# Start-up of the fused attention and convolution kernel: modulation-vector reduction in three column parts, adaLN weight staging, early x tiles and the first feature-major tile

A Trainium2 kernel in raw Bass for eight cores, reviewed for correctness before it was run.

## The reference

~~~python
import jax, jax.numpy as jnp
from jax import lax
import numpy as np
D_MODEL = 2048
BATCH = 1
SEQ = 16384
DEPTH = 1
HEAD_DIM = 128
HEADS_PER_GROUP = 8
DILATION_GROUPS = ((128, 1), (512, 4), (2048, 16))
N_GROUPS = len(DILATION_GROUPS)
N_QKV_HEADS = N_GROUPS * HEADS_PER_GROUP
ATTN_QKV_WIDTH = N_QKV_HEADS * HEAD_DIM
ATTN_OUT_WIDTH = HEADS_PER_GROUP * HEAD_DIM
ROT_DIM = HEAD_DIM // 4
ROPE_THETA = 500000.0
CONV_WIDTH = D_MODEL
CONV_K = 3
EPS = 1e-6
SPLIT_SIZES = (ATTN_QKV_WIDTH, ATTN_QKV_WIDTH, ATTN_QKV_WIDTH, ATTN_OUT_WIDTH,
               CONV_WIDTH, CONV_WIDTH, CONV_WIDTH, CONV_WIDTH,
               D_MODEL, D_MODEL)
PROJ_WIDTH = sum(SPLIT_SIZES)
SPLIT_POINTS = tuple(int(s) for s in np.cumsum(SPLIT_SIZES)[:-1])
NEG_INF = -1e30
kernel_name = "hybrid_dilated_attn_shortconv_gated_merge"
def rms_norm(x, g):
    xf = x.astype(jnp.float32)
    y = xf * lax.rsqrt(jnp.mean(xf * xf, axis=-1, keepdims=True) + EPS)
    return (y * g.astype(jnp.float32)).astype(x.dtype)
def rope_tables(positions, dtype):
    inv_freq = ROPE_THETA ** (-jnp.arange(0, ROT_DIM, 2, dtype=jnp.float32) / ROT_DIM)
    ang = positions.astype(jnp.float32)[..., None] * inv_freq
    return jnp.cos(ang)[:, :, None, :].astype(dtype), jnp.sin(ang)[:, :, None, :].astype(dtype)
def apply_partial_rope(t, cos, sin):
    half = ROT_DIM // 2
    t1, t2, rest = t[..., :half], t[..., half:ROT_DIM], t[..., ROT_DIM:]
    return jnp.concatenate([t1 * cos - t2 * sin, t1 * sin + t2 * cos, rest], axis=-1)
def dilated_window_attention(q, k, v, dilation, w_sub):
    B, S, H, Dh = q.shape
    span = dilation * w_sub
    Sp = ((S + span - 1) // span) * span
    L = Sp // dilation
    nb = L // w_sub
    def to_sub(t):
        t = jnp.pad(t, ((0, 0), (0, Sp - S), (0, 0), (0, 0)))
        t = t.reshape(B, L, dilation, H, Dh).transpose(0, 3, 2, 1, 4)
        return t.reshape(B, H, dilation, nb, w_sub, Dh)
    def with_prev(t):
        prev = jnp.pad(t[:, :, :, :-1], ((0, 0), (0, 0), (0, 0), (1, 0), (0, 0), (0, 0)))
        return jnp.concatenate([prev, t], axis=4)
    qs = to_sub(q)
    kk = with_prev(to_sub(k))
    vv = with_prev(to_sub(v))
    scores = jnp.einsum('bhrnqd,bhrnkd->bhrnqk', qs, kk).astype(jnp.float32) * (Dh ** -0.5)
    qi = jnp.arange(w_sub)[:, None]
    ki = jnp.arange(2 * w_sub)[None, :]
    dist = qi + w_sub - ki
    band = (dist >= 0) & (dist <= w_sub)
    first = (jnp.arange(nb)[:, None, None] > 0) | (ki[None] >= w_sub)
    mask = band[None] & first
    scores = jnp.where(mask, scores, NEG_INF)
    lse = jax.nn.logsumexp(scores, axis=-1)
    p = jnp.exp(scores - lse[..., None])
    out = jnp.einsum('bhrnqk,bhrnkd->bhrnqd', p, vv.astype(jnp.float32))
    out = out.reshape(B, H, dilation, L, Dh).transpose(0, 3, 2, 1, 4).reshape(B, Sp, H, Dh)[:, :S]
    lse = lse.reshape(B, H, dilation, L).transpose(0, 3, 2, 1).reshape(B, Sp, H)[:, :S]
    return out, lse
def causal_depthwise_conv(u, w):
    return lax.conv_general_dilated(
        u, w[:, None, :].astype(u.dtype), window_strides=(1,), padding=[(CONV_K - 1, 0)],
        dimension_numbers=('NWC', 'WIO', 'NWC'), feature_group_count=u.shape[-1])
def setup_inputs(seed: int = 0) -> dict:
    key = jax.random.key(seed)
    ks = jax.random.split(key, 13)
    f32 = jnp.float32
    x = jax.random.normal(ks[0], (BATCH, SEQ, D_MODEL), f32)
    c = jax.random.normal(ks[1], (BATCH, D_MODEL), f32)
    offset = jax.random.randint(ks[2], (BATCH, 1), 0, 1024, dtype=jnp.int32)
    positions = (jnp.arange(SEQ, dtype=jnp.int32)[None, :] + offset).astype(jnp.int32)
    g_pre = 1.0 + 0.05 * jax.random.normal(ks[3], (DEPTH, D_MODEL), f32)
    w_ada = 0.5 * D_MODEL ** -0.5 * jax.random.normal(ks[4], (DEPTH, D_MODEL, 3 * D_MODEL), f32)
    b_ada = 0.02 * jax.random.normal(ks[5], (DEPTH, 3 * D_MODEL), f32)
    w_in = D_MODEL ** -0.5 * jax.random.normal(ks[6], (DEPTH, D_MODEL, PROJ_WIDTH), f32)
    conv_w = CONV_K ** -0.5 * jax.random.normal(ks[7], (DEPTH, CONV_K, CONV_WIDTH), f32)
    w_attn_o = ATTN_OUT_WIDTH ** -0.5 * jax.random.normal(ks[8], (DEPTH, ATTN_OUT_WIDTH, D_MODEL), f32)
    w_conv_o = CONV_WIDTH ** -0.5 * jax.random.normal(ks[9], (DEPTH, CONV_WIDTH, D_MODEL), f32)
    w_o = D_MODEL ** -0.5 * jax.random.normal(ks[10], (DEPTH, D_MODEL, D_MODEL), f32)
    g_post = 1.0 + 0.05 * jax.random.normal(ks[11], (DEPTH, D_MODEL), f32)
    return {"x": x, "c": c, "positions": positions, "g_pre": g_pre, "w_ada": w_ada,
            "b_ada": b_ada, "w_in": w_in, "conv_w": conv_w, "w_attn_o": w_attn_o,
            "w_conv_o": w_conv_o, "w_o": w_o, "g_post": g_post}
def reference(x, c, positions, g_pre, w_ada, b_ada, w_in, conv_w, w_attn_o, w_conv_o, w_o, g_post):
    B, S, _ = x.shape
    cos, sin = rope_tables(positions, x.dtype)
    for l in range(DEPTH):
        mod = (c @ w_ada[l] + b_ada[l])[:, None, :]
        shift, scale, gate = jnp.split(mod, 3, axis=-1)
        h = rms_norm(x, g_pre[l]) * (1.0 + scale) + shift
        proj = h @ w_in[l]
        q, k, v, z_attn, cb, cc, cx, z_conv, g_attn, g_conv = jnp.split(proj, SPLIT_POINTS, axis=-1)
        q = apply_partial_rope(q.reshape(B, S, N_QKV_HEADS, HEAD_DIM), cos, sin)
        k = apply_partial_rope(k.reshape(B, S, N_QKV_HEADS, HEAD_DIM), cos, sin)
        q = q.reshape(B, S, N_GROUPS, HEADS_PER_GROUP, HEAD_DIM)
        k = k.reshape(B, S, N_GROUPS, HEADS_PER_GROUP, HEAD_DIM)
        v = v.reshape(B, S, N_GROUPS, HEADS_PER_GROUP, HEAD_DIM)
        outs, lses = [], []
        for g, (window, dilation) in enumerate(DILATION_GROUPS):
            o_g, lse_g = dilated_window_attention(q[:, :, g], k[:, :, g], v[:, :, g],
                                                  dilation, window // dilation)
            outs.append(o_g)
            lses.append(lse_g)
        alpha = jax.nn.softmax(jnp.stack(lses, axis=0), axis=0)
        o = jnp.sum(alpha[..., None] * jnp.stack(outs, axis=0), axis=0)
        o = o.astype(x.dtype).reshape(B, S, ATTN_OUT_WIDTH)
        y_attn = (o * jax.nn.silu(z_attn)) @ w_attn_o[l]
        u = causal_depthwise_conv(cc * cx, conv_w[l])
        y_conv = (cb * u * jax.nn.silu(z_conv)) @ w_conv_o[l]
        merged = jax.nn.sigmoid(g_attn) * y_attn + jax.nn.sigmoid(g_conv) * y_conv
        y = merged @ w_o[l]
        x = x + gate * rms_norm(y, g_post[l])
    return x
~~~

## The kernel before

This version passed the check below.

Parts that the change does not touch are left out, as marked.

~~~python
from contextlib import ExitStack
import numpy as np
import concourse.bass as bass
import concourse.mybir as mybir
from concourse.bass_utils import run_bass_kernel_spmd
F32 = mybir.dt.float32
BF16 = mybir.dt.bfloat16
I32 = mybir.dt.int32
U8 = mybir.dt.uint8
AF = mybir.ActivationFunctionType
ALU = mybir.AluOpType
ESZ = {F32: 4, BF16: 2, I32: 4, U8: 1}
NCORES = 8
D = 2048
SEQ = 16384
TOK = SEQ // NCORES
HALO = 2048
KC = D // 128
EPS = 1e-6
CELL = 256
ENGS = ("pe", "act", "dve", "pool", "sp")
SBUF_BYTES = 207 * 1024
# ... lines 23 to 26 left out
class Buf:
    def __init__(self, S, lo, shape, dtype, parts=128):
        self.S, self.lo, self.shape, self.dtype, self.parts = S, lo, list(shape), dtype, parts
        self.esz = ESZ[dtype]
# ... lines 31 to 68 left out
class Sched:
    def __init__(self, nc, stack, sbuf_bytes, n_dma_sems=12):
# ... lines 71 to 73 left out
        for e in ENGS:
            self.sems[e] = stack.enter_context(nc.semaphore("s_" + e))
# ... lines 76 to 81 left out
        for q in ("sp", "pool", "act"):
            for i in range(n_dma_sems):
                self.sems[("d", q, i)] = stack.enter_context(nc.semaphore("s_dma_%s%d" % (q, i)))
# ... lines 85 to 89 left out
        self.arena = stack.enter_context(nc.sbuf_tensor("arena", [128, sbuf_bytes], U8))
        self.psum = [stack.enter_context(nc.psum_tensor("pb%d" % i, [128, 512], F32)) for i in range(8)]
        self.sbuf_bytes = sbuf_bytes
        self.rr = {}
    def buf(self, lo, shape, dtype, parts=128):
        b = Buf(self, lo, shape, dtype, parts)
        assert b.hi <= self.sbuf_bytes, "arena overflow"
        return b
    def ps(self, bank, dtype=F32, parts=128, cols=None):
        t = self.psum[bank]
        ap = t[0:parts, :]
# ... lines 101 to 105 left out
    def cells(self, n):
        lo = len(self.cw["v"])
        self.cw["v"] += [None] * n
        self.cr["v"] += [dict() for _ in range(n)]
        return [View(None, "v", lo + i, lo + i + 1) for i in range(n)]
    def bank(self, pool):
        i = self.rr.get(pool, 0)
        self.rr[pool] = (i + 1) % len(pool)
        return pool[i]
# ... lines 115 to 118 left out
    def _deps(self, eng, reads, writes):
        need = {}
        def add(tok):
            if tok is None:
                return
            k, val = tok
            if k == "pe" and eng == "pe":
                return
            if need.get(k, 0) < val:
                need[k] = val
        for v in reads:
            cw, cr = self.cw[v.space], self.cr[v.space]
            for c in self._cells(v):
                add(cw[c])
                if v.space == "ps":
                    for k, val in cr[c].items():
                        if k != eng:
                            add((k, val))
        for v in writes:
            cw, cr = self.cw[v.space], self.cr[v.space]
            for c in self._cells(v):
                add(cw[c])
                for k, val in cr[c].items():
                    add((k, val))
        kn = self.known[eng]
        waits = []
        for k, val in need.items():
            if kn.get(k, 0) >= val:
                continue
            kn[k] = val
            waits.append((k, val))
        return waits
    def _record(self, tok, reads, writes):
# ... lines 152 to 156 left out
        for v in writes:
            cw, cr = self.cw[v.space], self.cr[v.space]
            for c in self._cells(v):
                cw[c] = tok
                cr[c] = {}
    def op(self, eng, fn, reads=(), writes=(), signal=True):
        waits = self._deps(eng, reads, writes)
        tok = (eng, self.cnt[eng] + 1)
        if signal:
            self.cnt[eng] += 1
            self.pending[eng] = False
        else:
            self.pending[eng] = True
        self._record(tok, reads, writes)
        self.ops[eng].append((waits, fn, ("inc", eng) if signal else None))
        return tok
    def dma(self, queue, out, in_, reads=(), writes=(), **kw):
# ... lines 174 to 177 left out
        sk = ("d", queue, i)
        if self.dma_val[(queue, i)] > 0 and kn.get(sk, 0) < self.dma_val[(queue, i)]:
            kn[sk] = self.dma_val[(queue, i)]
            waits.append((sk, self.dma_val[(queue, i)]))
# ... lines 182 to 188 left out
    def wait_tokens(self, eng, toks):
        kn = self.known[eng]
        waits = []
        for k, val in toks:
            if kn.get(k, 0) < val:
                kn[k] = val
                waits.append((k, val))
        if waits:
            self.ops[eng].append((waits, None, None))
    def replay(self, block):
# ... lines 199 to 215 left out
        def _(e):
            run(e, self.ops["pe"])
        @block.scalar
        def _(e):
# ... lines 220 to 229 left out
CF_GPRE = 0
CF_BADA = 16
CF_C = 48
CF_CONVW = 64
CF_INVF = 112
CF_ONE = 113
CF_HV = 114
CF_EPS = 115
NCF = 116
GEN = (0, 1, 2, 3)
HIB = (4, 5, 6, 7)
ALLB = (0, 1, 2, 3, 4, 5, 6, 7)
SBK = (4, 5)
PTB = 6
OBK = 7
GROUPS = (1, 0, 2)
HG = (128, 512, 2048)
B_Q, B_K, B_V, B_Z, B_CV, B_GA, B_GC, B_CO, B_WO = 0, 24, 48, 72, 80, 144, 160, 176, 192
NBLK = 208
KB = 1024
# ... lines 250 to 266 left out
def build_program():
    nc = bass.Bass("TRN2", target_bir_lowering=False)
    xin = nc.dram_tensor("xin", [HALO + TOK, D], F32, kind="ExternalInput").ap()
    pos_d = nc.dram_tensor("pos32", [128, HALO + TOK], I32, kind="ExternalInput").ap()
    cf_d = nc.dram_tensor("cstf", [128, NCF], F32, kind="ExternalInput").ap()
    id_d = nc.dram_tensor("ident", [128, 128], F32, kind="ExternalInput").ap()
    mk_d = nc.dram_tensor("masks", [128, 1024], F32, kind="ExternalInput").ap()
    bg_d = nc.dram_tensor("bgate", [1, D], F32, kind="ExternalInput").ap()
    gp_d = nc.dram_tensor("gpost", [128, D], F32, kind="ExternalInput").ap()
    wada_d = nc.dram_tensor("wada", [KC, 128, 3 * D], F32, kind="ExternalInput").ap()
    w_d = nc.dram_tensor("wblk", [NBLK, 128, KC * 128], F32, kind="ExternalInput").ap()
    wao_d = nc.dram_tensor("wao", [16, 128, 8 * 128], F32, kind="ExternalInput").ap()
    out_d = nc.dram_tensor("out", [TOK, D], F32, kind="ExternalOutput").ap()
    q_d = [nc.dram_tensor("qs%d" % g, [1024, TOK], BF16).ap() for g in range(3)]
    k_d = [nc.dram_tensor("ks%d" % g, [1024, TOK], BF16).ap() for g in range(3)]
    kh_d = [nc.dram_tensor("kh%d" % g, [1024, HG[g]], BF16).ap() for g in range(3)]
    v_d = [nc.dram_tensor("vs%d" % g, [TOK, 1024], BF16).ap() for g in range(3)]
    vh_d = [nc.dram_tensor("vh%d" % g, [HG[g], 1024], BF16).ap() for g in range(3)]
    o_d = [nc.dram_tensor("os%d" % g, [TOK, 1024], F32).ap() for g in range(3)]
    md_d = [nc.dram_tensor("md%d" % g, [TOK, 16], F32).ap() for g in range(3)]
    gg_d = nc.dram_tensor("ggs", [128, D], F32).ap()
    with ExitStack() as st:
        S = Sched(nc, st, SBUF_BYTES)
        top = [0]
        def small(shape, dtype, parts=128):
            lo = top[0]
            n = int(np.prod(shape)) * ESZ[dtype]
            top[0] = (lo + n + CELL - 1) // CELL * CELL
            return S.buf(lo, shape, dtype, parts)
        cf = small([NCF], F32)
        identB = small([128], BF16)
        msk = small([1024], BF16)
        onesF = small([128], F32)
        modv = small([32], F32)
        modraw = small([32], F32)
        hT_h2 = small([KC, 2], BF16)
        pcarry = small([16, 2], F32)
        cch = small([2], F32)
        negm = [small([4], F32) for _ in range(2)]
        HT0 = 5 * KB
        assert top[0] <= HT0, top[0]
        RG0 = HT0 + 64 * KB
        GC0 = RG0 + 32 * KB
        MI0 = GC0 + 32 * KB
        MISC = SBUF_BYTES - MI0
        class Region:
            def __init__(self, lo, size):
                self.p, self.end = lo, lo + size
            def buf(self, shape, dtype, parts=128):
                lo = (self.p + CELL - 1) // CELL * CELL
                self.p = lo + int(np.prod(shape)) * ESZ[dtype]
                assert self.p <= self.end, "region overflow by %d" % (self.p - self.end)
                return S.buf(lo, shape, dtype, parts)
        O = [S.buf(HT0 + 16 * KB * i, [KC, 512], BF16) for i in range(4)]
        H3b = S.buf(GC0 + 16 * KB, [KC, 512], BF16)
        TB = [O[0], O[1], O[0], H3b, O[2], O[1], O[0], O[3]]
        OT = TB[4:]
        slotF = [S.buf(RG0 + 4 * KB * i, [KC, 128], BF16) for i in range(16)]
        slotT = [S.buf(RG0 + 4 * KB * i, [4, 512], BF16) for i in range(16)]
        slotF += [S.buf(O[3].lo + 4 * KB * i, [KC, 128], BF16) for i in range(4)]
        slotT += [S.buf(O[3].lo + 4 * KB * i, [4, 512], BF16) for i in range(4)]
        r1 = Region(MI0, MISC)
        xt = [r1.buf([D], F32) for _ in range(2)]
        xh = [r1.buf([D], BF16) for _ in range(8)]
        kst1 = [r1.buf([512], BF16) for _ in range(6)]
        stat = [r1.buf([8], F32) for _ in range(4)]
        r1 = Region(MI0 + 55 * KB, MISC - 55 * KB)
        t1 = (r1.buf([512], F32), r1.buf([512], F32))
        t0 = (r1.buf([512], F32), r1.buf([512], F32))
        tabH = [t0, t1]
        vst1 = [r1.buf([512], BF16) for _ in range(3)]
        rt1 = [r1.buf([512], F32) for _ in range(4)]
        wadab = [S.buf(HT0 + 16 * KB + 8 * KB * i, [2048], F32) for i in range(6)]
        acc = S.buf(xh[4].lo, [4096], F32)
        assert acc.hi <= xh[7].hi
        cosO = S.buf(GC0, [TOK], F32)
        sinO = S.buf(GC0 + 8 * KB, [TOK], F32)
        ra = Region(MI0, MISC)
        ua = []
        for i in range(2):
            ua.append(dict(q=ra.buf([TOK], BF16), kO=ra.buf([TOK], BF16), vO=ra.buf([16, 128], BF16)))
        smb = [ra.buf([512], F32) for _ in range(2)]
        pb_ = [ra.buf([256], BF16) for _ in range(8)]
        ptb = [ra.buf([1024], BF16) for _ in range(2)]
        ost = [ra.buf([4, 128], F32) for _ in range(2)]
        md_sb = [ra.buf([16, 8, 2], F32) for _ in range(3)]
        ra_small = ra.p
        for i in range(2):
            ua[i].update(kH=ra.buf([TOK], BF16), vH=ra.buf([16, 128], BF16))
        kst2 = [S.buf(ua[0]["kH"].lo + 4 * KB * i, [TOK], BF16) for i in range(3)]
        kst3 = [S.buf(GC0 + 16 * KB + 4 * KB * i, [TOK], BF16) for i in range(3)]
        khn = S.buf(GC0 + 28 * KB, [TOK], BF16)
        khs = [ra.buf([512], BF16) for _ in range(2)]
        vhs = [ra.buf([4, 128], BF16) for _ in range(2)]
        vst2 = [ra.buf([512], BF16) for _ in range(3)]
        rt2 = [ra.buf([512], F32) for _ in range(4)]
        assert kst2[2].hi <= t1[0].lo and khs[0].lo >= t1[1].hi and vst2[0].lo == vst1[0].lo and rt2[0].lo == rt1[0].lo
        rg = Region(MI0, 40 * KB)
        gw = [rg.buf([D], F32) for _ in range(2)]
        gacc = rg.buf([D], F32)
        gpb = rg.buf([D], F32)
        brow = rg.buf([D], F32, parts=1)
        assert rg.p <= md_sb[0].lo
        assert rg.p <= kst2[0].lo
        CV0 = SBUF_BYTES - 12544
        aT = S.buf(CV0 - 16 * KB, [8, 1024], BF16)
        rc = Region(CV0, 12544)
        ccs = [rc.buf([512], F32) for _ in range(2)]
        szc = ccs
        pbuf = rc.buf([1026], F32)
        ubuf = rc.buf([1024], F32)
        sg = [S.buf(CV0 + 2 * KB * i, [512], F32) for i in range(4)]
        assert ua[1]["vH"].hi <= CV0
        gcT = S.buf(GC0, [KC, 1024], BF16)
        mT = [S.buf(MI0, [KC, 1024], BF16), S.buf(HT0 + 16 * KB, [KC, 1024], BF16)]
        def comb_bufs(base, size):
            r = Region(base, size)
# ... lines 384 to 387 left out
        CB = [comb_bufs(MI0, aT.lo - MI0), comb_bufs(HT0 + 16 * KB, 32 * KB)]
        yb = [None] * 6
        yb[0:4] = [S.buf(HT0 + x * KB, [D], F32) for x in (0, 8, 48, 56)]
        ry = Region(MI0 + 32 * KB, MISC - 32 * KB)
        yb[4:6] = [ry.buf([D], F32) for _ in range(2)]
        xo = [ry.buf([D], F32) for _ in range(2)]
# ... lines 394 to 408 left out
        NU = len(units)
# ... lines 410 to 415 left out
        issued = set()
        def w_issue(u, j):
            if u >= NU or (u, j) in issued:
                return
            issued.add((u, j))
            b = units[u][j]
            dst = slotF[unit_slot(u) + j]
            if isinstance(b, tuple):
                S.dma("pool", dst.ap[:, 0:8, :], wao_d[b[1]].rearrange("p (a b) -> p a b", a=8), writes=[dst.all()])
            else:
                S.dma("pool", dst.ap, w_d[b].rearrange("p (a b) -> p a b", a=KC), writes=[dst.all()])
        def w_done(u, j):
            if u in (2, 3):
                return
            nxt = u + 4 if u < 2 else u + 2
            if nxt < NU - 2:
                w_issue(nxt, j)
        ucur = [0]
        def next_unit(first):
# ... lines 435 to 437 left out
            return u
        def feat(u, j, rhs, n=512, nk=KC, pool=GEN):
            wb = slotF[unit_slot(u) + j]
            pv = S.ps(S.bank(pool), cols=(0, n))
            for kc in range(nk):
                r = rhs(kc)
                S.op("pe", lambda e, kc=kc, r=r: e.matmul(pv.ap, lhsT=wb.ap[:, kc, :], rhs=r.ap,
                                                          start=(kc == 0), stop=(kc == nk - 1)),
                     reads=[wb.v(kc), r], writes=[pv], signal=(kc == nk - 1))
            return pv
        def tokm(u, lhs, pool=GEN):
            s0 = unit_slot(u)
            pv = S.ps(S.bank(pool))
            for kc in range(KC):
                lv = lhs(kc)
                rv = slotT[s0 + kc // 4].v(kc % 4)
                S.op("pe", lambda e, kc=kc, lv=lv, rv=rv: e.matmul(pv.ap, lhsT=lv.ap, rhs=rv.ap,
                                                                  start=(kc == 0), stop=(kc == KC - 1)),
                     reads=[lv, rv], writes=[pv], signal=(kc == KC - 1))
            return pv
        def act_copy(dst, src):
            S.op("act", lambda e: e.copy(out=dst.ap, in_=src.ap), reads=[src], writes=[dst])
        def dve_copy(dst, src):
            S.op("dve", lambda e: e.tensor_copy(out=dst.ap, in_=src.ap), reads=[src], writes=[dst])
        def dve_tt(dst, a, b, op, extra=()):
            S.op("dve", lambda e: e.tensor_tensor(out=dst.ap, in0=a.ap, in1=b.ap, op=op), reads=[a, b] + list(extra), writes=[dst])
        def sub(v, ap):
            return View(ap, v.space, v.lo, v.hi)
        S.dma("sp", cf.ap, cf_d, writes=[cf.all()])
        S.dma("pool", identB.ap, id_d, writes=[identB.all()])
        S.dma("pool", msk.ap, mk_d, writes=[msk.all()])
        S.op("dve", lambda e: e.memset(onesF.ap, 1.0), writes=[onesF.all()])
        def xload(k):
            x_ = xt[k % 2]
            S.dma("sp", x_.ap, xin[128 * k:128 * k + 128, :], writes=[x_.all()])
        def xnorm(k):
            T, i = divmod(k, 4)
            x_ = xt[k % 2]
            s_ = stat[i]
            xh_ = xh[(T % 2) * 4 + i]
            S.op("act", lambda e: e.activation(out=xh_.ap, in_=x_.ap, func=AF.Square, accum_out=s_.ap[:, 0:1]),
                 reads=[x_.all()], writes=[xh_.all(), s_.all()])
            S.op("act", lambda e: e.activation(out=s_.ap[:, 2:3], in_=s_.ap[:, 0:1], func=AF.Sqrt, scale=1.0 / D,
                                               bias=cf.ap[:, CF_EPS:CF_EPS + 1]), reads=[s_.all(), cf.all()], writes=[s_.all()])
            S.op("dve", lambda e: e.reciprocal(out=s_.ap[:, 3:4], in_=s_.ap[:, 2:3]), reads=[s_.all()], writes=[s_.all()])
            S.op("dve", lambda e: e.tensor_scalar(out=xh_.ap, in0=x_.ap, scalar1=s_.ap[:, 3:4], scalar2=None, op0=ALU.mult),
                 reads=[x_.all(), s_.all()], writes=[xh_.all()])
        def prep_tr(T, p, bank):
            pb = S.ps(bank, BF16)
            for q in range(2):
                kc = 2 * p + q
                for i in range(4):
                    xh_ = xh[(T % 2) * 4 + i]
                    o = q * 512 + i * 128
                    S.op("pe", lambda e, xh_=xh_, kc=kc, o=o: e.transpose(out=pb.ap[:, o:o + 128], in_=xh_.ap[:, kc * 128:(kc + 1) * 128],
                                                                        identity=identB.ap),
                         reads=[xh_.v((kc * 128, kc * 128 + 128)), identB.all()], writes=[pb], signal=(q == 1 and i == 3))
            return pb
        def prep_ev(T, p, pb, dstb):
            for q in range(2):
                kc = 2 * p + q
                dst = dstb.v(kc)
                src = pb.ap[:, q * 512:q * 512 + 512]
                if p % 2 == 0:
                    S.op("act", lambda e, kc=kc, dst=dst, src=src: e.activation(
                        out=dst.ap, in_=src, func=AF.Identity, scale=modv.ap[:, kc:kc + 1], bias=modv.ap[:, 16 + kc:17 + kc]),
                        reads=[pb, modv.all()], writes=[dst])
                else:
                    S.op("dve", lambda e, kc=kc, dst=dst, src=src: e.tensor_scalar(
                        out=dst.ap, in0=src, scalar1=modv.ap[:, kc:kc + 1], scalar2=modv.ap[:, 16 + kc:17 + kc],
                        op0=ALU.mult, op1=ALU.add), reads=[pb, modv.all()], writes=[dst])
        events = {}
        etick = [0]
        def at(n, fn):
            events.setdefault(n, []).append(fn)
        def sub_tick():
            for fn in events.pop(etick[0], ()):
                fn()
            etick[0] += 1
        def plan_prep():
            for k in range(4, 32):
                n = (5 * (k - 4)) // 2
                at(n, lambda k=k: xnorm(k))
                if k + 2 < 32:
                    at(n + 1, lambda k=k: xload(k + 2))
            for T in range(1, 8):
                for p in range(8):
                    at(10 * (T - 1) + 8 + p, lambda T=T, p=p: prep_ev(T, p, prep_tr(T, p, S.bank(HIB)), TB[T]))
        def rope_tab(pos_ap, sv, cv, kv):
            inv2pi = float(np.float32(1.0 / (2.0 * np.pi)))
            MAGIC = 12582912.0
            C1 = 6.28125
            C2 = float(np.float32(2.0 * np.pi - 6.28125))
            PI_LO = 3.1415925
            S.dma("pool", sv.ap, pos_ap, writes=[sv])
            S.op("dve", lambda e: e.tensor_scalar(out=sv.ap, in0=sv.ap, scalar1=cf.ap[:, CF_INVF:CF_INVF + 1], scalar2=None, op0=ALU.mult),
                 reads=[sv, cf.all()], writes=[sv])
            S.op("dve", lambda e: e.tensor_scalar(out=kv.ap, in0=sv.ap, scalar1=inv2pi, scalar2=MAGIC, op0=ALU.mult, op1=ALU.add),
                 reads=[sv], writes=[kv])
            S.op("dve", lambda e: e.tensor_scalar(out=kv.ap, in0=kv.ap, scalar1=MAGIC, scalar2=None, op0=ALU.subtract),
                 reads=[kv], writes=[kv])
            for Cc in (C1, C2):
                S.op("dve", lambda e, Cc=Cc: e.scalar_tensor_tensor(out=sv.ap, in0=kv.ap, scalar=-Cc, in1=sv.ap, op0=ALU.mult, op1=ALU.add),
                     reads=[kv, sv], writes=[sv])
            S.op("dve", lambda e: e.tensor_scalar(out=sv.ap, in0=sv.ap, scalar1=PI_LO, scalar2=-PI_LO, op0=ALU.min, op1=ALU.max),
                 reads=[sv], writes=[sv])
            S.op("act", lambda e: e.activation(out=cv.ap, in_=sv.ap, func=AF.Sin, scale=0.5), reads=[sv], writes=[cv])
            S.op("act", lambda e: e.activation(out=sv.ap, in_=sv.ap, func=AF.Sin), reads=[sv], writes=[sv])
            S.op("dve", lambda e: e.tensor_tensor(out=cv.ap, in0=cv.ap, in1=cv.ap, op=ALU.mult), reads=[cv], writes=[cv])
            S.op("dve", lambda e: e.tensor_scalar(out=cv.ap, in0=cv.ap, scalar1=-2.0, scalar2=1.0, op0=ALU.mult, op1=ALU.add),
                 reads=[cv], writes=[cv])
        pm = S.ps(7)
        def mod_red(t):
            for i in range(16):
                o = 2048 * t + 128 * i
                S.op("pe", lambda e, i=i, o=o: e.matmul(pm.ap[:, 16 * t + i:16 * t + i + 1], lhsT=acc.ap[:, o:o + 128],
                                                        rhs=cf.ap[:, CF_ONE:CF_ONE + 1], start=True, stop=True),
                     reads=[acc.v((o, o + 128)), cf.all()], writes=[pm], signal=(i == 15))
            raw = modraw.v((16 * t, 16 * t + 16))
            dve_tt(raw, View(pm.ap[:, 16 * t:16 * t + 16], "ps", 7, 8), cf.v((CF_BADA + 16 * t, CF_BADA + 16 * t + 16)), ALU.add)
            if t == 1:
                S.op("dve", lambda e: e.scalar_tensor_tensor(out=modv.ap[:, 0:16], in0=raw.ap, scalar=1.0,
                                                             in1=cf.ap[:, CF_GPRE:CF_GPRE + 16], op0=ALU.add, op1=ALU.mult),
                     reads=[raw, cf.all()], writes=[modv.all()])
            else:
                dve_copy(modv.v((16, 32)), raw)
        wq = [(t, kc) for t in (1, 0) for kc in range(KC)]
        wtok = []
        def wada_load(n):
            t, kc = wq[n]
            w = wadab[n % 6]
            wtok.append(S.dma("sp", w.ap, wada_d[kc][:, 2048 * t:2048 * t + 2048], writes=[w.all()]))
        def wada_acc(n):
            t, kc = wq[n]
            w = wadab[n % 6]
            a = acc.v((2048 * t, 2048 * t + 2048))
            if kc == 0:
                S.op("dve", lambda e: e.tensor_scalar(out=a.ap, in0=w.ap, scalar1=cf.ap[:, CF_C:CF_C + 1], scalar2=None, op0=ALU.mult),
                     reads=[w.all(), cf.all()], writes=[a])
            else:
                S.op("dve", lambda e: e.scalar_tensor_tensor(
                    out=a.ap, in0=w.ap, scalar=cf.ap[:, CF_C + kc:CF_C + kc + 1], in1=a.ap, op0=ALU.mult, op1=ALU.add),
                    reads=[w.all(), a, cf.all()], writes=[a])
        xload(0)
        xload(1)
        for n in range(6):
            wada_load(n)
        for n in range(32):
            wada_acc(n)
            if n in (1, 2):
                xnorm(n - 1)
                xload(n + 1)
            if n in (9, 10):
                xnorm(n - 7)
            if n == 13:
                rope_tab(pos_d[:, 0:512], tabH[0][1].all(), tabH[0][0].all(), rt1[0].all())
            if n + 6 < 32:
                wada_load(n + 6)
            if n == 15:
                mod_red(1)
            if n == 26:
                xload(4)
                xload(5)
        S.wait_tokens("pool", [wtok[26]])
        for u in range(4):
            for j in range(4):
                w_issue(u, j)
        p0 = [prep_tr(0, p, p) for p in range(7)]
        mod_red(0)
        for p in range(7):
            prep_ev(0, p, p0[p], TB[0])
        prep_ev(0, 7, prep_tr(0, 7, 7), TB[0])
        plan_prep()
        def perm(g, T, dstb):
            if g == 0:
                return dstb.v((512 * T, 512 * T + 512)), (lambda ap: ap)
            if g == 1:
                v = dstb.v((512 * T, 512 * T + 512))
                return (sub(v, v.ap.rearrange("p (r j) -> p r j", r=4)), lambda ap: ap.rearrange("p (j r) -> p r j", r=4))
            v = dstb.all()
            return (sub(v, dstb.ap.rearrange("p (r i) -> p r i", r=16)[:, :, 32 * T:32 * T + 32]),
                    lambda ap: ap.rearrange("p (i r) -> p r i", r=16))
        def rope(pA, pB, ct, stb, c0, n, d1, d2, f, tmp):
            cs = ct.v((c0, c0 + n))
            sn = stb.v((c0, c0 + n))
            t = [x.v((0, n)) for x in tmp]
            dve_tt(t[0], pA, cs, ALU.mult)
            dve_tt(t[2], pA, sn, ALU.mult)
            dve_tt(t[1], pB, sn, ALU.mult)
            dve_tt(t[3], pB, cs, ALU.mult)
            dve_tt(d1, sub(t[0], f(t[0].ap)), sub(t[1], f(t[1].ap)), ALU.subtract)
            dve_tt(d2, sub(t[2], f(t[2].ap)), sub(t[3], f(t[3].ap)), ALU.add)
        kcnt = [0]
        vcnt = [0]
# ... lines 632 to 636 left out
        def rope_at(T, sv, cv, tmp):
            return lambda: rope_tab(pos_d[:, 512 * T:512 * T + 512], sv, cv, tmp)
        for T in range(1, 4):
            at(16 * T - 11, rope_at(T, tabH[T % 2][1].all(), tabH[T % 2][0].all(), rt1[0].all()))
        for T in range(4):
            cs = (512 * T, 512 * T + 512)
            at(78 + 4 * T, rope_at(4 + T, sinO.v(cs), cosO.v(cs), rt2[0].all()))
        hu = [next_unit(B_K + 16), next_unit(B_K + 20), next_unit(B_V + 16), next_unit(B_V + 20)]
        for T in range(4):
            hb = TB[T]
            tab = tabH[T % 2]
            hold = []
            for b in range(8):
# ... lines 650 to 653 left out
                if b < 2:
                    hold.append((pv, sb))
                    if b == 1:
                        rope(hold[0][0], hold[1][0], tab[0], tab[1], 0, 512, hold[0][1].all(), hold[1][1].all(), lambda ap: ap, rt1)
                        for x in range(2):
                            S.dma("sp", kh_d[2][128 * x:128 * x + 128, 512 * T:512 * T + 512], hold[x][1].ap,
# ... lines 660 to 666 left out
            for ch in range(2):
                for s_ in range(4):
                    pv = tokm(hu[2 + ch], lambda kc: hb.v(kc, (128 * s_, 128 * s_ + 128)))
                    store_v(pv, vst1, vh_d[2], c_vh[2][ch], 512 * T + 128 * s_, ch)
                    sub_tick()
        dve_copy(hT_h2.all(), H3b.v(None, (510, 512)))
        scale_qk = float(128 ** -0.5)
        quads = []
        apos = [0]
        def att_load(ui):
            g, h = GROUPS[ui // 8], ui % 8
            B = ua[ui % 2]
            def rows(dst, src, cells, n):
                for (p0, p1, r) in ((0, 16, 16 * h), (16, 32, 128 + 16 * h), (32, 128, 256 + 96 * h)):
                    cl = [cells[b] for b in range(r // 128, (r + p1 - p0 - 1) // 128 + 1)]
                    S.dma("sp", dst.ap[p0:p1, 0:n], src[r:r + p1 - p0, :], reads=cl, writes=[dst.v((0, n), p=(p0, p1))])
            kh = khn if g == 2 else khs[ui % 2]
            rows(kh, kh_d[g], c_kh[g], HG[g])
# ... lines 685 to 689 left out
            if g == 0:
                S.dma("sp", vO.ap, v_d[0][:, cols].rearrange("(n p) c -> p n c", p=128), reads=[cv], writes=[vO.all()])
                S.dma("sp", vhs[ui % 2].ap[:, 0, :], vh_d[0][:, cols], reads=[c_vh[0][h // 4]], writes=[vhs[ui % 2].v(0)])
            elif g == 1:
                for n in range(4):
                    S.dma("sp", vO.ap[:, 4 * n:4 * n + 4, :], v_d[1][512 * n:512 * n + 512, cols].rearrange("(p r) c -> p r c", r=4),
# ... lines 696 to 701 left out
        def att_perm(ui):
            if GROUPS[ui // 8] == 2:
                B = ua[ui % 2]
# ... lines 705 to 713 left out
        def kv_views(ui, g, t):
            B = ua[ui % 2]
# ... lines 716 to 721 left out
        def step_a(i):
            ui, b = quads[i]
            g, h = GROUPS[ui // 8], ui % 8
            B = ua[ui % 2]
            nm = negm[i % 2]
            for t4 in range(4):
                t = 4 * b + t4
                kp, _, kc_, _, _ = kv_views(ui, g, t)
                qv = B["q"].v((128 * t, 128 * t + 128))
                c0 = (t4 % 2) * 256
                for x, kv in enumerate((kp, kc_)):
                    pv = S.ps(SBK[t4 // 2], cols=(c0 + 128 * x, c0 + 128 * x + 128))
                    S.op("pe", lambda e, pv=pv, qv=qv, kv=kv: e.matmul(pv.ap, lhsT=qv.ap, rhs=kv.ap, start=True, stop=True),
                         reads=[qv, kv], writes=[pv], signal=(x == 1 and t4 % 2 == 1))
            for hb_ in range(2):
                t = 4 * b + 2 * hb_
                fl = [kv_views(ui, g, t + x)[4] for x in range(2)]
                m0 = {(True, True): 0, (True, False): 256, (False, False): 512}[tuple(fl)]
                pv = S.ps(SBK[hb_])
                sm = smb[hb_]
                mo = md_sb[g].ap[:, t:t + 2, h, 0]
                S.op("dve", lambda e, pv=pv, sm=sm, m0=m0: e.tensor_tensor(out=sm.ap, in0=pv.ap, in1=msk.ap[:, m0:m0 + 512], op=ALU.add),
                     reads=[pv, msk.all()], writes=[sm.all()])
                S.op("dve", lambda e, sm=sm, mo=mo: e.tensor_reduce(out=mo, in_=sm.ap.rearrange("p (t k) -> p t k", t=2), axis=mybir.AxisListType.X, op=ALU.max),
# ... lines 746 to 756 left out
        def step_b(i):
            pb = S.ps(PTB, BF16)
            for t4 in range(4):
                pr = pb_[(i % 2) * 4 + t4]
                for x in range(2):
                    o = (t4 * 2 + x) * 128
                    S.op("pe", lambda e, pr=pr, x=x, o=o: e.transpose(out=pb.ap[:, o:o + 128], in_=pr.ap[:, 128 * x:128 * x + 128], identity=identB.ap),
                         reads=[pr.all(), identB.all()], writes=[pb], signal=(t4 == 3 and x == 1))
            dve_copy(ptb[i % 2].all(), pb)
        def step_c(i):
            ui, b = quads[i]
            g, h = GROUPS[ui // 8], ui % 8
            pt = ptb[i % 2]
            for t4 in range(4):
                t = 4 * b + t4
                _, vp, _, vc, _ = kv_views(ui, g, t)
                pv = S.ps(OBK, cols=(128 * t4, 128 * t4 + 128))
                for x, vv in enumerate((vp, vc)):
                    lv = pt.v(((t4 * 2 + x) * 128, (t4 * 2 + x) * 128 + 128))
                    S.op("pe", lambda e, pv=pv, lv=lv, vv=vv, x=x: e.matmul(pv.ap, lhsT=lv.ap, rhs=vv.ap, start=(x == 0), stop=(x == 1)),
                         reads=[lv, vv], writes=[pv], signal=(t4 == 3 and x == 1))
            ob = ost[i % 2]
            pv = S.ps(OBK)
            S.op("act", lambda e: e.copy(out=ob.ap, in_=pv.ap.rearrange("p (t d) -> p t d", t=4)), reads=[pv], writes=[ob.all()])
            cols = slice(128 * h, 128 * h + 128)
            if g == 0:
                dst = o_d[0][512 * b:512 * b + 512, cols].rearrange("(t p) c -> p t c", p=128)
            elif g == 1:
                dst = o_d[1][512 * b:512 * b + 512, cols].rearrange("(p r) c -> p r c", r=4)
            else:
                dst = o_d[2][:, cols].rearrange("(p r) c -> p r c", r=16)[:, 4 * b:4 * b + 4, :]
            S.dma("sp", dst, ob.ap, reads=[ob.all()], writes=[c_o[g][h // 4][b]])
            if h == 7 and b == 3:
                rd = [c for hh in range(8) for c in c_mx[g][hh] + c_den[g][hh]]
                src = md_sb[g].ap.rearrange("p t h x -> p t (h x)")
                if g == 0:
                    S.dma("sp", md_d[0].rearrange("(t p) c -> p t c", p=128), src, reads=rd, writes=[c_md[0]])
                elif g == 1:
                    for n in range(4):
                        S.dma("sp", md_d[1][512 * n:512 * n + 512, :].rearrange("(p r) c -> p r c", r=4), src[:, 4 * n:4 * n + 4, :],
                              reads=rd, writes=[c_md[1]])
                else:
                    S.dma("sp", md_d[2].rearrange("(p r) c -> p r c", r=16), src, reads=rd, writes=[c_md[2]])
        ALLQ = 96
        later = []
        def tick():
# ... lines 803 to 808 left out
            if m == 0:
                if i < len(quads):
                    step_a(i)
                elif i < ALLQ:
                    return
            elif m == 1:
                if 0 <= i - 2 < ALLQ:
                    step_c(i - 2)
                if i < ALLQ:
                    ui, b = quads[i]
                    if ui % 8 < 7:
                        if b == 1:
                            att_load(ui + 1)
                        elif b == 3:
                            att_perm(ui + 1)
            elif 0 <= i - 1 < ALLQ:
                step_b(i - 1)
            if i <= ALLQ + 1:
# ... lines 827 to 832 left out
        def mk_gate():
            def ld(kc):
                w = gw[kc % 2]
                S.dma("sp", w.ap, wada_d[kc][:, 4096:6144], writes=[w.all()])
            def mul(kc):
                w = gw[kc % 2]
                if kc == 0:
                    S.op("dve", lambda e: e.tensor_scalar(out=gacc.ap, in0=w.ap, scalar1=cf.ap[:, CF_C:CF_C + 1], scalar2=None, op0=ALU.mult),
                         reads=[w.all(), cf.all()], writes=[gacc.all()])
                else:
                    S.op("dve", lambda e: e.scalar_tensor_tensor(out=gacc.ap, in0=w.ap, scalar=cf.ap[:, CF_C + kc:CF_C + kc + 1], in1=gacc.ap,
                                                                 op0=ALU.mult, op1=ALU.add),
                         reads=[w.all(), gacc.all(), cf.all()], writes=[gacc.all()])
# ... lines 846 to 994 left out
        def comb_weights(hf):
            C = CB[hf]
# ... lines 997 to 1002 left out
            M = C["m"].all()
# ... lines 1004 to 1016 left out
        def comb_load(hf, s, ch):
            C = CB[hf]
# ... lines 1019 to 1023 left out
        def zunit(hf, ch, pool):
            C = CB[hf]
# ... lines 1026 to 1152 left out
def _fblocks(w, kc):
    K, N = w.shape
# ... lines 1155 to 1157 left out
def _tblocks(w):
    K, N = w.shape
    a = w.reshape(4, 4, 128, N // 512, 512)
    return np.ascontiguousarray(a.transpose(3, 0, 2, 1, 4)).reshape(N // 512 * 4, 128, 2048)
_PROG = {}
def kernel(x, c, positions, g_pre, w_ada, b_ada, w_in, conv_w, w_attn_o, w_conv_o, w_o, g_post):
# ... lines 1164 to 1199 left out
    NEG = f32(-1e30)
# ... lines 1201 to 1204 left out
    for core in range(NCORES):
# ... lines 1206 to 1220 left out
        cstf[:, CF_INVF] = np.tile(inv_freq, 8)
# ... lines 1222 to 1237 left out
~~~

## The change

The change restructures the prologue so that the modulation weights stream with less idle time. The shift half is split into two 1024-column parts that go through twelve 4 KB staging buffers (`wadas`), and the reduction is split into a PE half (`mod_pe`) and a DVE half (`mod_dve`). Two extra x buffers (`xe`), laid over space that `H3b` uses later, are meant to hold x tiles 6 and 7 ahead of time. The first rope table moves to the front so that it overlaps the first weight loads.

~~~diff
--- before.py
+++ after.py
@@ -336,8 +336,10 @@
         tabH = [t0, t1]
         vst1 = [r1.buf([512], BF16) for _ in range(3)]
         rt1 = [r1.buf([512], F32) for _ in range(4)]
         wadab = [S.buf(HT0 + 16 * KB + 8 * KB * i, [2048], F32) for i in range(6)]
+        wadas = [S.buf(HT0 + 16 * KB + 4 * KB * i, [1024], F32) for i in range(12)]
+        xe = [S.buf(H3b.lo + 8 * KB * i, [D], F32) for i in range(2)]
         acc = S.buf(xh[4].lo, [4096], F32)
         assert acc.hi <= xh[7].hi
         cosO = S.buf(GC0, [TOK], F32)
         sinO = S.buf(GC0 + 8 * KB, [TOK], F32)
@@ -466,14 +468,16 @@
         S.dma("sp", cf.ap, cf_d, writes=[cf.all()])
         S.dma("pool", identB.ap, id_d, writes=[identB.all()])
         S.dma("pool", msk.ap, mk_d, writes=[msk.all()])
         S.op("dve", lambda e: e.memset(onesF.ap, 1.0), writes=[onesF.all()])
+        def xbuf(k):
+            return xe[k - 6] if k in (6, 7) else xt[k % 2]
         def xload(k):
-            x_ = xt[k % 2]
+            x_ = xbuf(k)
             S.dma("sp", x_.ap, xin[128 * k:128 * k + 128, :], writes=[x_.all()])
         def xnorm(k):
             T, i = divmod(k, 4)
-            x_ = xt[k % 2]
+            x_ = xbuf(k)
             s_ = stat[i]
             xh_ = xh[(T % 2) * 4 + i]
             S.op("act", lambda e: e.activation(out=xh_.ap, in_=x_.ap, func=AF.Square, accum_out=s_.ap[:, 0:1]),
                  reads=[x_.all()], writes=[xh_.all(), s_.all()])
@@ -517,10 +521,11 @@
         def plan_prep():
             for k in range(4, 32):
                 n = (5 * (k - 4)) // 2
                 at(n, lambda k=k: xnorm(k))
-                if k + 2 < 32:
-                    at(n + 1, lambda k=k: xload(k + 2))
+                nx = {4: 8, 5: 9, 6: 32, 7: 32}.get(k, k + 2)
+                if nx < 32:
+                    at(n + 1, lambda nx=nx: xload(nx))
             for T in range(1, 8):
                 for p in range(8):
                     at(10 * (T - 1) + 8 + p, lambda T=T, p=p: prep_ev(T, p, prep_tr(T, p, S.bank(HIB)), TB[T]))
         def rope_tab(pos_ap, sv, cv, kv):
@@ -546,32 +551,45 @@
             S.op("dve", lambda e: e.tensor_tensor(out=cv.ap, in0=cv.ap, in1=cv.ap, op=ALU.mult), reads=[cv], writes=[cv])
             S.op("dve", lambda e: e.tensor_scalar(out=cv.ap, in0=cv.ap, scalar1=-2.0, scalar2=1.0, op0=ALU.mult, op1=ALU.add),
                  reads=[cv], writes=[cv])
         pm = S.ps(7)
-        def mod_red(t):
-            for i in range(16):
-                o = 2048 * t + 128 * i
-                S.op("pe", lambda e, i=i, o=o: e.matmul(pm.ap[:, 16 * t + i:16 * t + i + 1], lhsT=acc.ap[:, o:o + 128],
+        parts = [(2048, 2048), (0, 1024), (1024, 1024)]
+        def mod_pe(m):
+            c0, n = parts[m]
+            b0, nb = c0 // 128, n // 128
+            for i in range(nb):
+                o = c0 + 128 * i
+                S.op("pe", lambda e, i=i, o=o: e.matmul(pm.ap[:, b0 + i:b0 + i + 1], lhsT=acc.ap[:, o:o + 128],
                                                         rhs=cf.ap[:, CF_ONE:CF_ONE + 1], start=True, stop=True),
-                     reads=[acc.v((o, o + 128)), cf.all()], writes=[pm], signal=(i == 15))
-            raw = modraw.v((16 * t, 16 * t + 16))
-            dve_tt(raw, View(pm.ap[:, 16 * t:16 * t + 16], "ps", 7, 8), cf.v((CF_BADA + 16 * t, CF_BADA + 16 * t + 16)), ALU.add)
-            if t == 1:
+                     reads=[acc.v((o, o + 128)), cf.all()], writes=[pm], signal=(i == nb - 1))
+        def mod_dve(m):
+            c0, n = parts[m]
+            b0, nb = c0 // 128, n // 128
+            src = View(pm.ap[:, b0:b0 + nb], "ps", 7, 8)
+            bada = cf.v((CF_BADA + b0, CF_BADA + b0 + nb))
+            if m == 0:
+                raw = modraw.v((16, 32))
+                dve_tt(raw, src, bada, ALU.add)
                 S.op("dve", lambda e: e.scalar_tensor_tensor(out=modv.ap[:, 0:16], in0=raw.ap, scalar=1.0,
                                                              in1=cf.ap[:, CF_GPRE:CF_GPRE + 16], op0=ALU.add, op1=ALU.mult),
                      reads=[raw, cf.all()], writes=[modv.all()])
             else:
-                dve_copy(modv.v((16, 32)), raw)
-        wq = [(t, kc) for t in (1, 0) for kc in range(KC)]
+                dve_tt(modv.v((16 + b0, 16 + b0 + nb)), src, bada, ALU.add)
+        wq = [(m, kc) for m in range(3) for kc in range(KC)]
         wtok = []
+        def wada_buf(n):
+            m, kc = wq[n]
+            return wadab[n % 6] if m == 0 else wadas[(n - 16 + 8) % 12]
         def wada_load(n):
-            t, kc = wq[n]
-            w = wadab[n % 6]
-            wtok.append(S.dma("sp", w.ap, wada_d[kc][:, 2048 * t:2048 * t + 2048], writes=[w.all()]))
+            m, kc = wq[n]
+            c0, nn = parts[m]
+            w = wada_buf(n)
+            wtok.append(S.dma("sp", w.ap, wada_d[kc][:, c0:c0 + nn], writes=[w.all()]))
         def wada_acc(n):
-            t, kc = wq[n]
-            w = wadab[n % 6]
-            a = acc.v((2048 * t, 2048 * t + 2048))
+            m, kc = wq[n]
+            c0, nn = parts[m]
+            w = wada_buf(n)
+            a = acc.v((c0, c0 + nn))
             if kc == 0:
                 S.op("dve", lambda e: e.tensor_scalar(out=a.ap, in0=w.ap, scalar1=cf.ap[:, CF_C:CF_C + 1], scalar2=None, op0=ALU.mult),
                      reads=[w.all(), cf.all()], writes=[a])
             else:
@@ -581,33 +599,26 @@
         xload(0)
         xload(1)
         for n in range(6):
             wada_load(n)
-        for n in range(32):
+        rope_tab(pos_d[:, 0:512], tabH[0][1].all(), tabH[0][0].all(), rt1[0].all())
+        for n in range(48):
             wada_acc(n)
+            if n < 10:
+                wada_load(n + 6)
+            elif n < 16:
+                wada_load(2 * n - 4)
+                wada_load(2 * n - 3)
+            elif n < 20:
+                wada_load(n + 12)
             if n in (1, 2):
                 xnorm(n - 1)
                 xload(n + 1)
             if n in (9, 10):
                 xnorm(n - 7)
-            if n == 13:
-                rope_tab(pos_d[:, 0:512], tabH[0][1].all(), tabH[0][0].all(), rt1[0].all())
-            if n + 6 < 32:
-                wada_load(n + 6)
             if n == 15:
-                mod_red(1)
-            if n == 26:
-                xload(4)
-                xload(5)
-        S.wait_tokens("pool", [wtok[26]])
-        for u in range(4):
-            for j in range(4):
-                w_issue(u, j)
-        p0 = [prep_tr(0, p, p) for p in range(7)]
-        mod_red(0)
-        for p in range(7):
-            prep_ev(0, p, p0[p], TB[0])
-        prep_ev(0, 7, prep_tr(0, 7, 7), TB[0])
+                mod_pe(0)
+                prep_ev(0, 7, prep_tr(0, 7, 7), TB[0])
         plan_prep()
         def perm(g, T, dstb):
             if g == 0:
                 return dstb.v((512 * T, 512 * T + 512)), (lambda ap: ap)
~~~

## The check

The check is the build for the chip, then a run in the instruction-level simulator with its race detector on. The run must end, and the outputs must be finite and agree with the reference within bounds. The ways it can end:

A. it passes
B. a data race: two accesses to the same memory (SBUF, PSUM or DRAM) that nothing orders, a PSUM bank conflict among them
C. a semaphore race: a wait that different increments can meet, or an increment or clear that is not ordered with a wait and can change what the wait sees
D. deadlock or hang: instructions wait on each other for ever, whether the build finds the cycle, the simulator stops, or the run times out
E. NaN or inf turns up in an output or on the way
F. wrong values: finite, but they differ from the reference by more than the check allows
G. a read of memory that was never written or still holds another tile's data, or an access out of bounds
H. the build refuses the kernel: no space, an operand or instruction that the hardware rules do not allow, or a check of the builder such as low-precision accumulation
I. the chip stops the program with an error

## The review, before the run

**Modulation vector (least trusted place).** `modv` feeds every `prep_ev` as scale and bias. In the new text only `mod_dve` writes it: `modv[:, 0:16]` when m == 0, columns 16 and up otherwise. `mod_dve` is defined, but no line calls it. `mod_pe` is called once, as `mod_pe(0)`, so parts 1 and 2 are never reduced either.

The old `mod_red(1)` and `mod_red(0)` calls are gone. At n == 15, `prep_ev(0, 7, prep_tr(0, 7, 7), TB[0])` reads `modv.ap[:, kc:kc + 1]` for kc 14 and 15. `modv` is a private `small` buffer, so nothing else has filled those bytes and the simulator supplies NaN. `_deps` does not object: an unwritten cell has token None, and `add` returns on None.

**First feature tile.** `TB[0]` needs kc 0..15. The old code transposed and evacuated p = 0..6 and then p = 7. Only p = 7 remains, so kc 0..13 of `TB[0]` (`O[0]`, below the `wadab` area) are never written for T = 0. `plan_prep` starts at T = 1. The first `tokm` and the first projections read those chunks as they stand.

**Projection weights.** The loop `for u in range(4): for j in range(4): w_issue(u, j)` is deleted. The remaining visible path is `w_done`, which issues u + 4 or u + 2 and so never a unit below 4. The `hu` units are the first four, and their weights are never loaded into `slotF`/`slotT`. PE has no token of a weight load to wait on and proceeds.

**x tiles.** `xload` runs for k = 0..3, then from `plan_prep` for 8, 9 and later. Tiles 4..7 are never loaded. `xnorm(4)` and `xnorm(5)` normalise old blocks 2 and 3. `xnorm(6)` and `xnorm(7)` read `xe`, which nothing writes first.

**adaLN loads.**
- Initial loads cover 0..5, and n < 10 gives 6..15.
- n = 10..15 gives 16..27, and n = 16..19 gives 28..31.
- Loads 32..47 are missing, yet `wada_acc` runs to 47. `wada_acc(32)` uses `wadas[(32-8)%12]` = `wadas[0]`, last filled by load 20. That is stale but finite, and its sum is unused.

**Checked and safe.**
- Aliasing of `wadas` on `wadab`: load 16 goes to `wadas[8]`, which lies in `wadab[4]`, last read by `wada_acc(10)`. It is issued after that op, and the cell tracker orders it. Load 28 reuses `wadas[8]` after `wada_acc(16)`.
- `acc` over `xh[4..7]`: `xnorm(4)` comes after the accumulate loop in trace order and is tracked by cells.
- Bank 7: `mod_pe(0)` and the transposes are both on PE in program order, and no engine reads `pm` between them. The evacuation waits for the signalled last transpose.
- Early `rope_tab`: its buffers start at MI0 + 55 KB, clear of `xt`, `xh`, `kst1` and `stat`.
- Semaphores: every wait comes from tokens already recorded, and the last matmul of `mod_pe` signals. Nothing waits on a later op, so a hang is unlikely.
- Shapes: `pm.ap[:, b0:b0+nb]` and the `CF_BADA` slices match. No operand breaks a builder rule, and no removed name is still used in the visible code.

**Outcome.** The program should build, and no unordered access appears. The missing prologue lets NaN from unwritten SBUF enter `TB[0]` through `modv`, and enter the first matmuls through both operands. Every later `prep_ev` also uses `modv`, so all tokens are affected and finite wrong values are not plausible. The remaining doubt is whether the tool names this NaN or an uninitialised read.

A 2%, B 2%, C 1%, D 2%, E 62%, F 3%, G 23%, H 4%, I 1%

Forecast: E

## The result

The version read memory that it had not written, or went out of bounds.

~~~text
RuntimeError: Attempt to read data for sbuf tensor arena (id: 6) accessed memory that's uninitialized
~~~

## The repair

A later version passed the same check. Against the failing version:

~~~diff
--- before.py
+++ after.py
@@ -602,28 +602,49 @@
             wada_load(n)
         rope_tab(pos_d[:, 0:512], tabH[0][1].all(), tabH[0][0].all(), rt1[0].all())
         for n in range(48):
             wada_acc(n)
             if n < 10:
                 wada_load(n + 6)
             elif n < 16:
                 wada_load(2 * n - 4)
                 wada_load(2 * n - 3)
-            elif n < 20:
+            elif n < 36:
                 wada_load(n + 12)
             if n in (1, 2):
                 xnorm(n - 1)
                 xload(n + 1)
             if n in (9, 10):
                 xnorm(n - 7)
             if n == 15:
                 mod_pe(0)
-                prep_ev(0, 7, prep_tr(0, 7, 7), TB[0])
+                p0 = [prep_tr(0, p, p) for p in range(7)]
+            if n == 20:
+                mod_dve(0)
+            if n == 36:
+                for k in range(4, 8):
+                    xload(k)
+            if n == 31:
+                mod_pe(1)
+            if n == 37:
+                mod_dve(1)
+            if n == 41:
+                for p in range(4):
+                    prep_ev(0, p, p0[p], TB[0])
+        S.wait_tokens("pool", [wtok[44]])
+        for u in range(4):
+            for j in range(4):
+                w_issue(u, j)
+        mod_pe(2)
+        mod_dve(2)
+        for p in range(4, 7):
+            prep_ev(0, p, p0[p], TB[0])
+        prep_ev(0, 7, prep_tr(0, 7, 7), TB[0])
         plan_prep()
         def perm(g, T, dstb):
             if g == 0:
                 return dstb.v((512 * T, 512 * T + 512)), (lambda ap: ap)
             if g == 1:
                 v = dstb.v((512 * T, 512 * T + 512))
                 return (sub(v, v.ap.rearrange("p (r j) -> p r j", r=4)), lambda ap: ap.rearrange("p (j r) -> p r j", r=4))
             v = dstb.all()
             return (sub(v, dstb.ap.rearrange("p (r i) -> p r i", r=16)[:, :, 32 * T:32 * T + 32]),
~~~

## Which parts matter

Each of these was run through the same check:

- only the part of the repair at lines 611 to 611 (from `elif n < 20:`) of the failing version: read memory that it had not written, or went out of bounds, as before
- only the part of the repair at lines 620 to 620 (from `prep_ev(0, 7, prep_tr(0, 7, 7), TB[0])`) of the failing version: was refused by the build ("IndexError: list index out of range /   line 1265, in kernel: _PROG["nc"] = build_program() /   line 633, in build_program: S.wait_tokens("pool", [wtok[44]])")

## Why

The rewritten prologue lost the lines that write buffers read later. At least four sets of bytes in `arena` are read with no visible writer.

- **`modv`.** The deleted `mod_red(1)` and `mod_red(0)` were the writers. The new writer, `mod_dve`, is defined but never called. `prep_ev(0, 7, prep_tr(0, 7, 7), TB[0])` takes the DVE branch, because p = 7 is odd, and reads `modv.ap[:, kc:kc + 1]` and `modv.ap[:, 16 + kc:17 + kc]`.
- **`TB[0]`.** This is `O[0]`, which ends at HT0 + 16 KB, where `wadab` and `wadas` begin. Only p = 7 is evacuated for tile 0, so chunks kc 0 to 13 have no writer before tile 0 is projected. `plan_prep` starts at T = 1.
- **Weights of the first four units.** The `w_issue` loop over `range(4)` is gone. `w_done` issues only u + 4 or u + 2. The six `wadab` buffers end at RG0, so they do not fill `slotF[0]` to `slotF[15]`. They do cover `slotF[16]` to `slotF[19]`, which lie over `O[3]`; the lines that give each unit its slots are left out.
- **`xe`.** `xnorm(6)` and `xnorm(7)` read it. No `xload(6)` or `xload(7)` is issued.

`_deps` does not stop these reads. A cell never written holds None, and `add` returns at `if tok is None`. The instruction is therefore issued with no wait for a producer. All of these buffers lie in the one SBUF tensor `arena`, so the message fits each of them.

The message does not say which read came first. DVE must wait for the last transpose before it reads `modv`. PE can go on from that transpose to the first projection, whose weights and first chunks have no producer to wait for. Either could be the read that stopped the run.

**The repair.** It has two parts.

The part at line 620 restores the writers:
- `mod_dve(0)`, `mod_dve(1)` and `mod_dve(2)` fill all of `modv`, with `mod_pe(1)` and `mod_pe(2)` feeding the last two.
- The transposes p = 0 to 6 and their `prep_ev` calls fill the rest of `TB[0]`.
- `xload(4)` to `xload(7)` fill the x tiles.
- The `w_issue` loop fills the weight slots.

These calls write the real values, so the repair cures the fault and does not merely silence the check.

The part at line 611 changes `elif n < 20:` to `elif n < 36:`. The failing version makes 6 + 10 + 12 + 4 = 32 loads, numbers 0 to 31. The repaired one makes 6 + 10 + 12 + 20 = 48.

The runs of parts agree with this:
- Line 611 alone still read unwritten memory. It adds loads 32 to 47, and every `wadas` buffer had already been filled by loads 20 to 31. `wada_acc(32)` and later read stale data, not unwritten data.
- Line 620 alone was refused with `IndexError: list index out of range` at `wtok[44]`, because the list then held 32 tokens.

Both parts together pass. With line 620 and a wait index that exists, but without line 611, the second 1024-column part of the shift half would sum stale weights. Wrong values are the expected outcome (not run).

In the failing version `xnorm(4)` and `xnorm(5)` would also normalise tiles 2 and 3, left in `xt`. That is a wrong-value fault, and the run stopped without reporting it.

The evidence does not settle which restored writers would be enough to silence the message. No smaller piece of the line 620 part was run.

## On a chip

By the code, it would do harm: no token holds these reads back, so the engines would use whatever bytes SBUF held for `modv`, most of `TB[0]`, the first weights and `xe`, and the results would be wrong. What SBUF holds at the start of a kernel on the chip is not shown.

## The review in hindsight

The review named the cause and chose another letter. It found `mod_dve` uncalled, `TB[0]` filled only for p = 7, the `w_issue` loop deleted and x tiles 4 to 7 unloaded. It also gave the reason nothing waits: "`add` returns on None".

That nothing else had filled those bytes was right. The step that went wrong is the use made of "the simulator supplies NaN", which was carried on to "The missing prologue lets NaN from unwritten SBUF enter `TB[0]`". The review assumed that the read would be let through and that NaN would be the first symptom.

The check lists the ways the run can end. A read of never-written memory is its own case, and for the reads of `modv` and of the first weights here it comes before any value computed from that read. The review's own finding that these bytes had no writer was already that case. Its closing doubt, "whether the tool names this NaN or an uninitialised read", was the right question, weighed the wrong way at 62% to 23%.

The load count, 0 to 31 with 32 to 47 missing but stale and finite, was right. It agrees with the run in which extending the loads alone did not help.

## What to carry to other kernels

When a prologue is rescheduled, list each buffer that later code reads and find the call that writes it first; a helper that is defined but never called, or a loop that was deleted, can leave a buffer with no writer. A dependency tracker that treats "never written" as "nothing to wait for" will not report the gap. Count the loads a loop issues against the loads its consumers use and against any index into the token list: here 32 were issued where 48 were used, and the repair's wait wanted token 44.
